# A change to a kernel

A Trainium2 kernel in raw Bass. Each change is traced through the code before it is run; then its result is given, and at the end why.

## The reference

~~~python
import math
import jax, jax.numpy as jnp
from jax import lax
import numpy as np
D_MODEL = 1024
BATCH = 1
SEQ = 256
DEPTH = 1
D_MIX = D_MODEL
ATT_HEADS = 8
HEAD_DIM = 64
D_ATT = ATT_HEADS * HEAD_DIM
CONV_GROUPS = 8
D_CONV = D_MIX - D_ATT
CONV_WIDTH = 31
Q_BLOCK = 128
N_EXPERTS = 32
TOP_K = 4
D_FF = 1024
SWIGLU_LIMIT = 7.0
SWIGLU_ALPHA = 1.702
RMS_EPS = 1e-6
LN_EPS = 1e-5
MASK_VALUE = -1e30
D_IN = 3 * D_ATT + ATT_HEADS + 2 * D_CONV
kernel_name = "hybrid_fox_conformer_moe_layer"
def rmsnorm(x, g):
    xf = x.astype(jnp.float32)
    y = xf * lax.rsqrt(jnp.mean(xf * xf, axis=-1, keepdims=True) + RMS_EPS)
    return (y * g.astype(jnp.float32)).astype(x.dtype)
def layernorm(x, g, b):
    xf = x.astype(jnp.float32)
    mu = jnp.mean(xf, axis=-1, keepdims=True)
    var = jnp.mean(jnp.square(xf - mu), axis=-1, keepdims=True)
    y = (xf - mu) * lax.rsqrt(var + LN_EPS)
    return (y * g.astype(jnp.float32) + b.astype(jnp.float32)).astype(x.dtype)
def forgetting_attention(q, k, v, log_f):
    B, H, T, Dh = q.shape
    scale = 1.0 / math.sqrt(Dh)
    c = lax.cumsum(log_f, axis=2)
    k_pos = jnp.arange(T)
    n_blocks = T // Q_BLOCK
    def one_block(i):
        start = i * Q_BLOCK
        q_blk = lax.dynamic_slice_in_dim(q, start, Q_BLOCK, axis=2)
        c_blk = lax.dynamic_slice_in_dim(c, start, Q_BLOCK, axis=2)
        s = jnp.einsum('bhqd,bhkd->bhqk', q_blk, k).astype(jnp.float32) * scale
        s = s + c_blk[..., :, None] - c[..., None, :]
        q_pos = start + jnp.arange(Q_BLOCK)
        causal = k_pos[None, :] <= q_pos[:, None]
        s = jnp.where(causal, s, MASK_VALUE)
        p = jax.nn.softmax(s, axis=-1).astype(v.dtype)
        return jnp.einsum('bhqk,bhkd->bhqd', p, v)
    o = lax.map(one_block, jnp.arange(n_blocks))
    o = jnp.transpose(o, (1, 0, 3, 2, 4))
    return o.reshape(B, T, H * Dh)
def conformer_conv(glu_in, w_dw, b_dw, ln_g, ln_b):
    a, g = jnp.split(glu_in, 2, axis=-1)
    u = a * jax.nn.sigmoid(g)
    y = lax.conv_general_dilated(
        u, w_dw[:, None, :], window_strides=(1,),
        padding=[(CONV_WIDTH - 1, 0)],
        dimension_numbers=('NWC', 'WIO', 'NWC'),
        feature_group_count=D_CONV) + b_dw
    y = layernorm(y, ln_g, ln_b)
    return jax.nn.silu(y)
def moe_ffn(x, w_router, b_router, w_gu, b_gu, w_down, b_down):
    logits = (x @ w_router + b_router).astype(jnp.float32)
    top_vals, top_idx = lax.top_k(logits, TOP_K)
    top_w = jax.nn.softmax(top_vals, axis=-1)
    gates = jnp.sum(jax.nn.one_hot(top_idx, N_EXPERTS, dtype=jnp.float32)
                    * top_w[..., None], axis=1).astype(x.dtype)
    def expert(acc, params):
        wgu_e, bgu_e, wd_e, bd_e, gate_e = params
        h = x @ wgu_e + bgu_e
        hg, hu = h[:, :D_FF], h[:, D_FF:]
        hg = jnp.minimum(hg, SWIGLU_LIMIT)
        hu = jnp.clip(hu, -SWIGLU_LIMIT, SWIGLU_LIMIT)
        act = (hu + 1.0) * (hg * jax.nn.sigmoid(SWIGLU_ALPHA * hg))
        y = act @ wd_e + bd_e
        return acc + gate_e[:, None] * y, None
    acc0 = jnp.zeros_like(x)
    out, _ = lax.scan(expert, acc0, (w_gu, b_gu, w_down, b_down, gates.T))
    return out
def setup_inputs(seed: int = 0) -> dict:
    key = jax.random.key(seed)
    ks = jax.random.split(key, 20)
    f32 = jnp.float32
    nrm = lambda k, shape, s: jax.random.normal(k, shape, f32) * s
    return {
        "x": nrm(ks[0], (BATCH, SEQ, D_MODEL), 1.0),
        "norm_mix_g": 1.0 + nrm(ks[1], (D_MODEL,), 0.02),
        "w_in": nrm(ks[2], (D_MODEL, D_IN), D_MODEL ** -0.5),
        "b_f": jax.random.uniform(ks[3], (ATT_HEADS,), f32, 1.0, 5.0),
        "b_glu": nrm(ks[4], (2 * D_CONV,), 0.02),
        "w_dw": nrm(ks[5], (CONV_WIDTH, D_CONV), CONV_WIDTH ** -0.5),
        "b_dw": nrm(ks[6], (D_CONV,), 0.02),
        "ln_g": 1.0 + nrm(ks[7], (D_CONV,), 0.02),
        "ln_b": nrm(ks[8], (D_CONV,), 0.02),
        "w_out": nrm(ks[9], (D_MIX, D_MODEL), D_MIX ** -0.5),
        "norm_ffn_g": 1.0 + nrm(ks[10], (D_MODEL,), 0.02),
        "w_router": nrm(ks[11], (D_MODEL, N_EXPERTS), D_MODEL ** -0.5),
        "b_router": nrm(ks[12], (N_EXPERTS,), 0.01),
        "w_gu": nrm(ks[13], (N_EXPERTS, D_MODEL, 2 * D_FF), D_MODEL ** -0.5),
        "b_gu": nrm(ks[14], (N_EXPERTS, 2 * D_FF), 0.02),
        "w_down": nrm(ks[15], (N_EXPERTS, D_FF, D_MODEL), D_FF ** -0.5),
        "b_down": nrm(ks[16], (N_EXPERTS, D_MODEL), 0.02),
        "norm_final_g": 1.0 + nrm(ks[17], (D_MODEL,), 0.02),
    }
def reference(x, norm_mix_g, w_in, b_f, b_glu, w_dw, b_dw, ln_g, ln_b, w_out,
              norm_ffn_g, w_router, b_router, w_gu, b_gu, w_down, b_down,
              norm_final_g):
    B, T, D = x.shape
    h = x
    for _ in range(DEPTH):
        xn = rmsnorm(h, norm_mix_g)
        proj = xn @ w_in
        o0 = 0
        q = proj[..., o0:o0 + D_ATT]; o0 += D_ATT
        k = proj[..., o0:o0 + D_ATT]; o0 += D_ATT
        v = proj[..., o0:o0 + D_ATT]; o0 += D_ATT
        f_logit = proj[..., o0:o0 + ATT_HEADS]; o0 += ATT_HEADS
        glu_in = proj[..., o0:o0 + 2 * D_CONV] + b_glu
        heads = lambda t: jnp.transpose(t.reshape(B, T, ATT_HEADS, HEAD_DIM), (0, 2, 1, 3))
        log_f = jax.nn.log_sigmoid((f_logit + b_f).astype(jnp.float32))
        log_f = jnp.transpose(log_f, (0, 2, 1))
        att_o = forgetting_attention(heads(q), heads(k), heads(v), log_f)
        conv_o = conformer_conv(glu_in, w_dw, b_dw, ln_g, ln_b)
        mixed = jnp.concatenate([att_o, conv_o], axis=-1)
        h = h + mixed @ w_out
        hn = rmsnorm(h, norm_ffn_g).reshape(B * T, D)
        h = h + moe_ffn(hn, w_router, b_router, w_gu, b_gu, w_down, b_down).reshape(B, T, D)
    return rmsnorm(h, norm_final_g)
_drawn_inputs = setup_inputs
def setup_inputs(seed=0):
    import zlib
    import numpy as np
    out = dict(_drawn_inputs(seed))
    spreads = {}
    factors = {'b_gu': 5.555, 'b_down': 6.379, 'norm_final_g': 2.869}
    for name, (base, spread) in spreads.items():
        noise = np.random.default_rng([zlib.crc32(name.encode()), seed]).standard_normal(out[name].shape)
        drawn = base * np.exp(spread * noise) if base else spread * noise
        out[name] = __import__('jax').numpy.asarray(drawn.astype(out[name].dtype))
    for name, factor in factors.items():
        out[name] = (out[name] * factor).astype(out[name].dtype)
    return out
~~~

## The kernel

This version passes the check below. Parts that the changes do not touch are left out, as marked.

~~~python
from contextlib import ExitStack
import concourse.bass as bass
import numpy as np
from concourse import mybir
F32 = mybir.dt.float32
BF16 = mybir.dt.bfloat16
I32 = mybir.dt.int32
U32 = mybir.dt.uint32
ALU = mybir.AluOpType
ACT = mybir.ActivationFunctionType
AX = mybir.AxisListType
P = 128
# ... lines 13 to 16 left out
RMS_EPS = 1e-6
# ... lines 18 to 21 left out
CAP = 64
def hybrid_layer(nc, x, norm_mix_g, w_in, b_f, b_glu, w_dw, b_dw, ln_g, ln_b, w_out, norm_ffn_g,
                 w_router, b_router, w_gu, b_gu, w_down, b_down, norm_final_g, out):
    _, SEQ, D = x.shape
    HEADS = b_f.shape[0]
    D_CONV = b_dw.shape[0]
    D_ATT = D - D_CONV
    DH = D_ATT // HEADS
    TAPS = w_dw.shape[0]
    E = w_router.shape[1]
    D_FF = w_down.shape[1]
    TB = SEQ // P
    KB = D // P
    CB = D_CONV // P
    FB = D_FF // P
    HALF = D // 2
# ... lines 38 to 50 left out
    LOOP_FROM = E % UNROLL
# ... lines 52 to 61 left out
    with ExitStack() as ctx:
        def sb(name, shape, dt):
            return ctx.enter_context(nc.sbuf_tensor(name, shape, dt))
        def sem(name):
            return ctx.enter_context(nc.semaphore(name))
# ... lines 67 to 70 left out
        region_m = sb("region_m", [P, 4224], F32)
        CONV_Y, T1_PARTS = 2176, 1536
        x_sb = region_q[:, :].rearrange("p (t d) -> p t d", t=TB)
        q_aug = region_q[:, :].rearrange("p (h t) -> p h t", h=HEADS)
        hn = region_q[:, :].rearrange("p (t d) -> p t d", t=TB)
        gate_h, sig_h, up_h = (region_q[:, 512 * n:512 * (n + 1)] for n in range(3))
        result = hn
        xn = region_k[:, :].rearrange("p (t d) -> p t d", t=TB)
        k_aug = region_k[:, :].rearrange("p (h t) -> p h t", h=HEADS)
        h_t = region_k[:, :].rearrange("p (k t) -> p k t", k=KB)
# ... lines 81 to 84 left out
        act_t_flat, y_sb, scatter_flat = (region_x[:, 512 * n:512 * (n + 1)] for n in (1, 2, 3))
        act_t = act_t_flat.rearrange("p (j n) -> p j n", j=4)
        scatter_sb = scatter_flat.rearrange("p (j n) -> p j n", j=4)
# ... lines 88 to 96 left out
        final_gain = region_m[:, CONV_Y + 1024:CONV_Y + 2048]
# ... lines 98 to 107 left out
        ident = sb("ident", [P, P], F32)
# ... lines 109 to 120 left out
        wr_sb = sb("wr_sb", [P, KB, E], F32)
        br_row = sb("br_row", [P, E], F32)
        stat = sb("stat", [P, 16], F32)
        spare = sb("spare", [P, 3 * SEQ], F32)
        ln_s = spare[:, SEQ:3 * SEQ].rearrange("p (n t) -> p n t", n=2)
        logits_t = spare[0:E, 0:SEQ]
# ... lines 127 to 130 left out
        logits = sb("logits", [P, TB, E], F32)
# ... lines 132 to 143 left out
        select = sb("select", [P, TB, CAP], BF16)
        weighted = sb("weighted", [P, TB, 3 * CAP], F32)
        resid = ctx.enter_context(nc.psum_tensor("resid", [P, TB, D], F32))
        work = ctx.enter_context(nc.psum_tensor("work", [P, 4, 512], F32))
        GATE_BANK, UP_BANK, TURN_BANK, OUT_BANK = range(4)
# ... lines 149 to 152 left out
        x_again_in, bdown_in, decay_in, result_out = sem("x_again_in"), sem("bdown_in"), sem("decay_in"), sem("result_out")
# ... lines 154 to 163 left out
        ln_step, normed, swish_sig, conv_ready = sem("ln_step"), sem("normed"), sem("swish_sig"), sem("conv_ready")
        scores_done, max_step, max_ready, exp_done, sum_step, probs_ready = sem("scores_done"), sem("max_step"), sem("max_ready"), sem("exp_done"), sem("sum_step"), sem("probs_ready")
        probs_turned, probs_t_ready, att_done, att_copied = sem("probs_turned"), sem("probs_t_ready"), sem("att_done"), sem("att_copied")
        conv_added, h_done, h_copied, h_squared, h_mean, h_root, h_scale = sem("conv_added"), sem("h_done"), sem("h_copied"), sem("h_squared"), sem("h_mean"), sem("h_root"), sem("h_scale")
        h1_copied, h_turned, ht_ready = sem("h1_copied"), sem("h_turned"), sem("ht_ready")
        part_act, part_dve, part_pool = sem("part_act"), sem("part_dve"), sem("part_pool")
        logits_done, logits_t_ready, logits_turned = sem("logits_done"), sem("logits_t_ready"), sem("logits_turned")
        top_step, top_diff, top_exp, gates_ready, chosen_ready = sem("top_step"), sem("top_diff"), sem("top_exp"), sem("gates_ready"), sem("chosen_ready")
        places_done, gates_turned, gates_t_ready, place_ready, over_ready = sem("places_done"), sem("gates_turned"), sem("gates_t_ready"), sem("place_ready"), sem("over_ready")
        select_ready, gathered, tok_t_ready = sem("select_ready"), sem("gathered"), sem("tok_t_ready")
        weighted_ready, weighted_turned, scatter_ready = sem("weighted_ready"), sem("weighted_turned"), sem("scatter_ready")
        gate_clamped, up_clamped, sig_ready, glu_ready, act_ready = sem("gate_clamped"), sem("up_clamped"), sem("sig_ready"), sem("glu_ready"), sem("act_ready")
        act_turned, act_t_ready, y_ready, scattered = sem("act_turned"), sem("act_t_ready"), sem("y_ready"), sem("scattered")
# ... lines 177 to 184 stand in the diff
            s = first_slot(name)
            view = ring[:, s * SLOT:(s + 2) * SLOT]
            return view.rearrange("p (k n) -> p k n", k=4 if name.startswith("out") else KB)
        def chunk(s):
# ... lines 189 to 191 left out
        def experts(eng, one, peel=0):
            first = LOOP_FROM + peel
            for e in range(first):
                one(e, e, 0)
            with eng.Fori(0, LOOPS - peel // UNROLL) as turn:
                for u in range(UNROLL):
                    one(turn * UNROLL + (first + u), first + u, turn)
        def extras(eng, one):
            eng.wait_ge(over_ready, 1)
            total = eng.value_load(over_all[0:1, 0:1], min_val=0, max_val=E)
            with eng.If(total > 0):
                with eng.Fori(0, E) as e:
                    more = eng.value_load(over[0:1, 0, bass.ds(e, 1)], min_val=0, max_val=1)
                    before = eng.value_load(over[0:1, 1, bass.ds(e, 1)], min_val=0, max_val=E)
                    with eng.If(more > 0):
                        with eng.Fori(0, SEQ // CAP - 1) as r:
                            one(e, r + 1, before * (SEQ // CAP - 1) + r)
            return total
        block = ctx.enter_context(nc.Block())
        @block.sync
        def _(sp):
            for t in range(TB):
                sp.dma_start(x_sb[:, t, :], x[0, t * P:(t + 1) * P, :]).then_inc(x_in[t], 16)
            at = 0
            for vec, n in ((norm_mix_g, KB), (b_glu, 2 * CB), (b_dw, CB), (ln_g, CB), (ln_b, CB), (norm_ffn_g, KB)):
                sp.dma_start(vec_rows[at:at + n, :], vec.rearrange("(a p) -> a p", p=P)).then_inc(vecs_in, 16)
                at += n
            sp.dma_start(dw_rows, w_dw).then_inc(dw_in, 16)
            for name in PIECES:
                s = first_slot(name)
                if name.startswith("out"):
                    first = D_ATT if name == "out_conv" else 0
                    src = w_out[first:first + HALF, :].rearrange("(k p) n -> p k n", p=P)
# ... lines 225 to 227 left out
                sp.dma_start(piece(name), src).then_inc(slot_full[s], 16)
                if name == "glu_g":
                    src = b_gu.rearrange("(e g) (u h n) -> g u e h n", g=2, u=2, h=2)
                    for part in range(3):
                        for g in range(2):
                            for u in range(2):
                                c = (2 * g + u) * HALF
                                sp.dma_start(bgu_raw[32 * part:32 * part + 32, c:c + HALF], src[g, u]).then_inc(bgu_in, 16)
            released = {"glu_a": (proj_done, 5), "glu_g": (proj_done, 5), "q": (proj_done, 7), "k": (proj_done, 9),
                        "v": (proj_done, 11), "out_conv": (conv_added, 1), "out_att": (h_done, 3)}
            last_use = {ROWS_SLOT: ((vecs_turned, 1),), DECAY_SLOT: ((decay_in, 32), (count_ready, 1)),
                        BGU_SLOT: ((bgu_cast, 4),), X_SLOT: ((x_added, 1),), SLOTS - 1: ((logits_done, TB),)}
            def load_chunk(e, i, s):
                if i < UP_CHUNKS:
                    sp.dma_start(chunk(s), w_gu[e, i * P:(i + 1) * P, :]).then_inc(slot_full[s], 16)
                else:
                    j = 2 * (i - UP_CHUNKS)
                    src = w_down[e, j * P:(j + 2) * P, :].rearrange("(b p) n -> p b n", p=P)
                    sp.dma_start(chunk(s).rearrange("p (b n) -> p b n", b=2), src).then_inc(slot_full[s], 16)
            def expert(e, k, turn):
                for i in range(CHUNKS):
                    number = CHUNKS * k + i
                    if number >= SLOTS:
                        sp.wait_ge(slots_used, turn * (UNROLL * CHUNKS) + number - SLOTS + 1)
                    elif number in last_use:
                        for used in last_use[number]:
                            sp.wait_ge(*used)
                    elif number >= FIRST_PIECE:
                        sp.wait_ge(*released[PIECES[(number - FIRST_PIECE) // 2]])
                    load_chunk(e, i, slot_of(k, i))
            experts(sp, expert, peel=UNROLL)
            def extra(e, r, o):
                sp.wait_ge(slots_used, o * CHUNKS + CHUNKS * E)
# ... lines 261 to 270 stand in the diff
            pool.wait_ge(ident_step, 1)
            nc.gpsimd.affine_select(out=ident[:, :], in_=ident[:, :], compare_op=ALU.not_equal, fill=1.0,
                                    base=0, pattern=[[-1, P]], channel_multiplier=1).then_inc(ident_ready, 1)
            nc.gpsimd.memset(u_pad[:, :, 0:PAD], 0.0).then_inc(pads_ready, 1)
# ... lines 275 to 288 left out
            nc.gpsimd.iota(count_i, pattern=[[1, SEQ]], base=1, channel_multiplier=0).then_inc(count_step, 1)
# ... lines 290 to 305 left out
            def glu(c):
                pool.wait_ge(proj_copied, c + 2)
                nc.gpsimd.tensor_tensor(u_pad[:, c, PAD:PAD + SEQ], u_pad[:, c, PAD:PAD + SEQ], conv_y[:, c, :], ALU.mult)\
# ... lines 309 to 329 left out
            def third_part(t):
                pool.wait_ge(part_act, 2 * t + 2)
                nc.gpsimd.tensor_tensor(hn_parts[t][:, 2, :], hn[:, t, :], hn_parts[t][:, 1, :], ALU.subtract).then_inc(part_pool, 1)
# ... lines 333 to 337 left out
        def _(act):
            act.dma_start(wf_sb[:, :, :], w_in[:, F_COL:F_COL + HEADS].rearrange("(k p) n -> p k n", p=P)).then_inc(wf_in, 16)
            act.dma_start(bf_col[:, :], b_f.rearrange("(a b) -> a b", b=1)).then_inc(bf_in, 16)
            def mean_square(src, junk, into, done):
                nc.scalar.activation(junk, src, ACT.Square, accum_out=into).then_inc(done, 1)
            act.wait_ge(ident_ready, 1)
            nc.scalar.activation(stat[:, 15:16], ident[:, 0:1], ACT.Sqrt)
            for t in range(TB):
# ... lines 346 to 348 left out
                nc.scalar.activation(stat[:, 4 + t:5 + t], stat[:, 2 + t:3 + t], ACT.Sqrt).then_inc(x_root, 1)
            act.wait_ge(vecs_turned, 1)
            nc.scalar.activation(cols[:, :], work[:, 3, 0:36], ACT.Copy).then_inc(cols_ready, 1)
            nc.scalar.activation(dw_cols[:, :, :], work[:, 3, 64:64 + 32 * CB].rearrange("p (c j) -> p c j", c=CB)[:, :, 0:TAPS],
                                 ACT.Copy).then_inc(cols_ready, 1)
            act.dma_start(wr_sb[:, :, :], w_router.rearrange("(k p) n -> p k n", p=P)).then_inc(router_in, 16)
            act.dma_start(br_row[:, :], b_router.partition_broadcast(P)).then_inc(router_in, 16)
            act.wait_ge(proj_done, 1)
            act.wait_ge(bf_in, 16)
            nc.scalar.activation(fg[:, 0, :], work[0:HEADS, 0, 0:SEQ], ACT.Identity, bias=bf_col[:, :]).then_inc(proj_copied, 1)
# ... lines 359 to 365 left out
            for c in range(CB):
# ... lines 367 to 374 left out
                nc.scalar.activation(conv_odd[:, c, :], u_pad[:, c, 1:1 + SEQ], ACT.Copy, scale=dw_cols[:, c, 1:2]).then_inc(taps_started, 1)
                if c == 1:
                    act.wait_ge(bgu_in, 16 * 12)
                    nc.scalar.activation(flat[0:96, :], bgu_raw[0:96, :], ACT.Copy).then_inc(bgu_cast, 1)
# ... lines 379 to 382 left out
            for rows, rests in ((slice(32, 64), 1), (slice(64, 96), 2)):
                act.wait_ge(bgu_rest, rests)
                nc.scalar.activation(flat[rows, :], bgu_raw[rows, :], ACT.Copy).then_inc(bgu_cast, 1)
            def split_heads(n):
                dst, first = (q_aug if n < 8 else k_aug), 4 * (n % 2)
# ... lines 388 to 396 left out
            nc.scalar.activation(flat[64:96, :], bgu_raw[64:96, :], ACT.Copy).then_inc(bgu_cast, 1)
# ... lines 398 to 401 left out
            def copy_values(n):
                act.wait_ge(proj_done, n)
                nc.scalar.activation(v_sb[:, n - 10, :], work[:, BANK_OF[n], :], ACT.Copy).then_inc(proj_copied, 1)
# ... lines 405 to 419 left out
            def copy_output(qb):
                act.wait_ge(att_done, 2 if qb == 0 else len(GROUPS))
                nc.scalar.activation(att_y[:, :, qb * P:(qb + 1) * P], work[:, O_BANK, :].rearrange("p (k t) -> p k t", k=4),
                                     ACT.Copy).then_inc(att_copied, 1)
            exps(0)
            act.wait_ge(var_ready, 1)
            nc.scalar.activation(ln_s[:, 1, :], ln_s[:, 0, :], ACT.Sqrt).then_inc(root_ready, 1)
# ... lines 427 to 431 left out
            done.then_inc(swish_sig, 1)
            copy_values(11)
            exps(2)
            exps(3)
# ... lines 436 to 456 stand in the diff
                    nc.scalar.activation(hn_parts[t][:, 0, :], resid[:, t, :], ACT.Copy, scale=stat[:, 14 + t:15 + t]).then_inc(part_act, 1)
                else:
                    act.wait_ge(part_dve, t + 1)
# ... lines 460 to 480 stand in the diff
            act.wait_ge(top_diff, 1)
            nc.scalar.activation(top_w[:, 1, :, :], top_w[:, 0, :, :], ACT.Exp).then_inc(top_exp, 1)
            act.wait_ge(gates_turned, 1)
            act.wait_ge(moe_zeroed, 2)
            nc.scalar.activation(gates_t[0:E, :], work[0:E, TURN_BANK, 0:SEQ], ACT.Copy).then_inc(gates_t_ready, 1)
            def expert_pass(n, is_first=False):
                act.wait_ge(gate_clamped, n + 1)
                nc.scalar.activation(sig_h, gate_h, ACT.Sigmoid, scale=SWIGLU_ALPHA).then_inc(sig_ready, 1)
                act.wait_ge(act_turned, n + 1)
# ... lines 490 to 496 stand in the diff
            experts(act, lambda e, k, turn: expert_pass(e, is_first=(k == 0)))
# ... lines 498 to 513 stand in the diff
            for t in range(TB):
                inv_rms(t, stat[:, t:t + 1], (stat[:, 2 + t:3 + t], stat[:, 4 + t:5 + t]), stat[:, 6 + t:7 + t],
                        x_squared, x_mean, x_root, x_scale)
                V.tensor_scalar(xn[:, t, :], x_sb[:, t, :], stat[:, 6 + t:7 + t], None, ALU.mult).then_inc(xn_ready, 1)
            dve.wait_ge(cols_ready, 1)
            for n in range(4):
                t, g = n // 2, n % 2
                dve.wait_ge(xn_turned, n + 1)
                V.tensor_tensor(xn_t[:, 4 * g:4 * g + 4, t * P:(t + 1) * P], work[:, n, :].rearrange("p (k t) -> p k t", k=4),
                                cols[:, G_MIX + 4 * g:G_MIX + 4 * g + 4].unsqueeze(2).to_broadcast([P, 4, P]),
                                ALU.mult).then_inc(xnt_ready, 1)
            dve.wait_ge(proj_copied, 1)
            V.scalar_tensor_tensor(fg[:, 1, :], fg[:, 0, :], -1.0, fg[:, 0, :], ALU.mult, ALU.min).then_inc(fg_step, 1)
            dve.wait_ge(decay_exp, 1)
            V.tensor_scalar(fg[:, 3, :], fg[:, 2, :], 1.0, None, ALU.add).then_inc(fg_step, 1)
# ... lines 529 to 532 left out
            V.tensor_tensor_scan(fg[:, 4, :], fg[:, 1, :], fg[:, 5, :], 0.0, ALU.mult, ALU.add).then_inc(fg_step, 1)
            dve.wait_ge(fg_step, 5)
            V.tensor_scalar(fg[:, 2, :], fg[:, 4, :], 1.0 / SCALE, None, ALU.mult).then_inc(decay_ready, 1)
            V.tensor_scalar(fg[:, 3, :], fg[:, 4, :], -1.0 / SCALE, None, ALU.mult).then_inc(decay_ready, 1)
            FIRST = 2
            OPS = TAPS - FIRST + 1
            with dve.Fori(0, CB) as c:
                dve.wait_ge(taps_started, FIRST * c + FIRST)
                for j in range(FIRST, TAPS):
# ... lines 542 to 544 left out
                    V.scalar_tensor_tensor(acc, u_pad[:, c, j:j + SEQ], dw_cols[:, c, j:j + 1], acc, ALU.mult, ALU.add)\
                        .then_inc(tap_done, 1)
                dve.wait_ge(tap_done, c * OPS + OPS - 1)
                V.tensor_tensor(conv_y[:, c, :], conv_y[:, c, :], conv_odd[:, c, :], ALU.add).then_inc(tap_done, 1)
            dve.wait_ge(mean_done, 1)
            V.tensor_tensor(conv_y, conv_y, work[:, MEAN_BANK, 0:SEQ].unsqueeze(1).to_broadcast([P, CB, SEQ]), ALU.subtract)\
# ... lines 551 to 560 left out
            def normalise(g):
# ... lines 562 to 565 left out
                V.reciprocal(asum[:, g, 0:n], asum[:, g, 0:n]).then_inc(sum_step, 1)
# ... lines 567 to 578 left out
            V.tensor_scalar(ln_s[:, 0, :], work[:, VAR_BANK, 0:SEQ], LN_EPS, None, ALU.add).then_inc(var_ready, 1)
            normalise(0)
            dve.wait_ge(root_ready, 1)
            V.reciprocal(ln_s[:, 0, :], ln_s[:, 1, :]).then_inc(ln_step, 1)
            dve.wait_ge(ln_step, 1)
            V.tensor_tensor(conv_y, conv_y, ln_s[:, 0, :].unsqueeze(1).to_broadcast([P, CB, SEQ]), ALU.mult)\
# ... lines 585 to 589 left out
            for c in range(CB):
                V.tensor_scalar(conv_y[:, c, :], conv_y[:, c, :], cols[:, LN_G + c:LN_G + c + 1],
                                cols[:, LN_B + c:LN_B + c + 1], ALU.mult, ALU.add).then_inc(ln_step, 1)
            dve.wait_ge(ln_step, 1 + CB)
            V.tensor_tensor(conv_y, conv_y, ln_tmp, ALU.mult).then_inc(conv_ready, 1)
# ... lines 595 to 603 left out
            def then(ins):
                steps[0] += 1
                ins.then_inc(top_step, 1)
                dve.wait_ge(top_step, steps[0])
            dve.wait_ge(count_ready, 3)
            then(V.tensor_scalar(expert_no[:, :], count[:, 0:E], -1.0, None, ALU.add))
            dve.wait_ge(router_in, 32)
            def copy_h_turned(t, g):
                dve.wait_ge(h_turned, 2 * t + g + 1)
# ... lines 613 to 628 stand in the diff
                then(V.tensor_copy(top_i[:, t, :], top8_i[:, t, 0:TOP_K]))
                then(V.tensor_tensor(onehot[:, 0, t, :, :], expert_no[:, :].unsqueeze(1).to_broadcast([P, TOP_K, E]),
                                     top_i[:, t, :].unsqueeze(2).to_broadcast([P, TOP_K, E]), ALU.is_equal))
                then(V.tensor_reduce(chosen[:, t, :], onehot[:, 0, t, :, :].rearrange("p k e -> p e k"), AX.X, ALU.add))
                V.tensor_copy(chosen_b[:, t, :], chosen[:, t, :]).then_inc(chosen_ready, 1)
            dve.wait_ge(h_done, 1)
# ... lines 635 to 647 stand in the diff
                            ALU.mult).then_inc(place_ready, 1)
            dve.wait_ge(place_ready, 1)
            def select_tokens(e, r, g):
                dve.wait_ge(gathered, g)
                for t in range(TB):
                    done = V.tensor_scalar(select[:, t, :], count[:, bass.ds(r * CAP, CAP)], place[:, t, bass.ds(e, 1)], None,
                                           ALU.is_equal)
                done.then_inc(select_ready, 1)
            def weigh_tokens(e, r, n, is_first=False):
                if not is_first:
                    dve.wait_ge(weighted_turned, n)
                for t in range(TB):
                    done = V.tensor_scalar(weighted[:, t, CAP:2 * CAP], count[:, bass.ds(r * CAP, CAP)],
                                           place[:, t, bass.ds(e, 1)], gates[:, t, bass.ds(e, 1)], ALU.is_equal, ALU.mult)
                done.then_inc(weighted_ready, 1)
            def expert_pass(n):
                dve.wait_ge(slots_used, n * CHUNKS + UP_CHUNKS)
                V.tensor_scalar(gate_h, work[:, GATE_BANK, :], SWIGLU_LIMIT, None, ALU.min).then_inc(gate_clamped, 1)
                V.tensor_scalar(up_h, work[:, UP_BANK, :], SWIGLU_LIMIT, -SWIGLU_LIMIT, ALU.min, ALU.max).then_inc(up_clamped, 1)
                dve.wait_ge(gate_clamped, n + 1)
                dve.wait_ge(sig_ready, n + 1)
                V.tensor_tensor(sig_h, sig_h, gate_h, ALU.mult).then_inc(glu_ready, 1)
                dve.wait_ge(glu_ready, n + 1)
                dve.wait_ge(up_clamped, n + 1)
                V.scalar_tensor_tensor(up_h, up_h, 1.0, sig_h, ALU.add, ALU.mult).then_inc(act_ready, 1)
            def copy_tokens(g):
                dve.wait_ge(gathered, g + 1)
                V.tensor_tensor(tok_t, work[:, OUT_BANK, :].rearrange("p (k c) -> p k c", k=KB),
                                cols[:, G_FFN:G_FFN + KB].unsqueeze(2).to_broadcast([P, KB, CAP]), ALU.mult).then_inc(tok_t_ready, 1)
# ... lines 677 to 681 left out
            then(V.reduce_sum(top_s[:, 0, :], top_w[:, 1, :, :], AX.X))
            then(V.reciprocal(top_s[:, 1, :], top_s[:, 0, :]))
            then(V.tensor_tensor(top_w[:, 2, :, :], top_w[:, 1, :, :], top_s[:, 1, :].unsqueeze(2).to_broadcast([P, TB, TOP_K]),
                                 ALU.mult))
            for t in range(TB):
                then(V.tensor_tensor(onehot[:, 1, t, :, :], onehot[:, 0, t, :, :],
                                     top_w[:, 2, t, :].unsqueeze(2).to_broadcast([P, TOP_K, E]), ALU.mult))
            V.tensor_reduce(gates[:, :, :], onehot[:, 1, :, :, :].rearrange("p t k e -> p t e k"), AX.X, ALU.add)\
                .then_inc(gates_ready, 1)
            dve.wait_ge(gates_ready, 1)
            then(V.tensor_scalar(over_f[:, 0, :], work[0:1, TURN_BANK, TB * E:TB * E + E], float(CAP), None, ALU.is_gt))
            then(V.memset(over_f[:, 3, :], 1.0))
            then(V.tensor_tensor_scan(over_f[:, 1, :], over_f[:, 3, :], over_f[:, 0, :], 0.0, ALU.mult, ALU.add))
            then(V.tensor_tensor(over_f[:, 2, :], over_f[:, 1, :], over_f[:, 0, :], ALU.subtract))
            then(V.tensor_copy(over[:, 0, :], over_f[:, 0, :]))
            then(V.tensor_copy(over[:, 1, :], over_f[:, 2, :]))
            V.tensor_copy(over_all[:, :], over_f[:, 1, E - 1:E]).then_inc(over_ready, 1)
            def expert(e, k, turn):
                weigh_tokens(e, 0, e, is_first=(k == 0))
# ... lines 701 to 705 left out
                select_tokens(e, r, o + (E + 1))
                copy_tokens(o + (E + 1))
                weigh_tokens(e, r, o + E)
                expert_pass(o + E)
# ... lines 710 to 719 stand in the diff
                return nc.tensor.matmul(out_, lhsT, rhs, start=start, stop=stop, skip_group_check=True)
            def keep_warm(n, out_):
                for _ in range(n):
                    mm(out_, ident[:, :], ident[:, :], True, True)
            pe.wait_ge(ident_ready, 1)
            keep_warm(10, resid[:, 0, 0:P])
            def turn_normed(n):
                t, g = n // 2, n % 2
                pe.wait_ge(xn_ready, t + 1)
                for j in range(4):
                    last = nc.tensor.transpose(work[:, n, j * P:(j + 1) * P], xn[:, t, (4 * g + j) * P:(4 * g + j + 1) * P], ident[:, :])
# ... lines 731 to 734 left out
            nc.tensor.transpose(work[:, 3, 0:36], vec_rows, ident[0:36, 0:36])
            pe.wait_ge(dw_in, 16)
            for c in range(CB):
                last = nc.tensor.transpose(work[:, 3, 64 + 32 * c:64 + 32 * c + TAPS], dw_rows[:, c * P:(c + 1) * P],
                                           ident[0:TAPS, 0:TAPS])
# ... lines 740 to 745 left out
            def columns(bank, at, name, c):
                for kb in range(KB):
                    last = mm(work[:, bank, at:at + SEQ], piece(name)[:, kb, c * P:(c + 1) * P], xn_t[:, kb, :], kb == 0, kb == KB - 1)
                return last
            keep_warm(4, resid[:, 0, 0:P])
            pe.wait_ge(xnt_ready, 4)
            pe.wait_ge(wf_in, 16)
            for kb in range(KB):
                last = mm(work[0:HEADS, 0, 0:SEQ], wf_sb[:, kb, :], xn_t[:, kb, :], kb == 0, kb == KB - 1)
# ... lines 755 to 759 left out
            for c in range(CB):
# ... lines 761 to 764 left out
                columns(BANK_OF[2 + c], SEQ, "glu_g", c).then_inc(proj_done, 1)
# ... lines 766 to 822 left out
            def project(name, t, h):
                for kb in range(4):
                    last = mm(resid[:, t, h * HALF:(h + 1) * HALF],
                              (conv_y if name == "out_conv" else att_y)[:, kb, t * P:(t + 1) * P],
                              piece(name)[:, kb, h * HALF:(h + 1) * HALF], False, False)
                return last
# ... lines 829 to 844 left out
            fill = [("out_conv", 0, 0), ("out_conv", 0, 1), ("out_att", 0, 0), ("out_att", 0, 1),
                    ("out_conv", 1, 0), ("out_conv", 1, 1)]
            pe.wait_ge(conv_ready, 1)
            arrived("out_conv")
            arrived("out_att")
            def fill_in(count_):
                for _ in range(count_):
                    name, t, h = fill.pop(0)
                    if (name, t, h) == ("out_att", 0, 0):
                        pe.wait_ge(att_copied, 1)
                    last = project(name, t, h)
                    if (name, t, h) == ("out_att", 0, 1):
                        last.then_inc(h_done, 1)
# ... lines 858 to 874 left out
            def turn_h(t, g):
                if t == 0:
                    pe.wait_ge(h_copied, 1)
                    pe.wait_ge(exp_done, len(GROUPS))
                else:
                    pe.wait_ge(h1_copied, g + 1)
                    if g > 0:
                        pe.wait_ge(ht_ready, 1)
                for j in range(4):
                    last = nc.tensor.transpose(work[:, HT_BANKS[t][g], j * P:(j + 1) * P], hn[:, t, (4 * g + j) * P:(4 * g + j + 1) * P],
                                               ident[:, :])
# ... lines 886 to 919 stand in the diff
                    mm(work[:, TURN_BANK, t * E:(t + 1) * E], (upto if s == t else ones_b)[:, :], chosen_b[:, s, :], s == 0, s == t)
            for s in range(TB):
                last = mm(work[0:1, TURN_BANK, TB * E:TB * E + E], ones_b[:, 0:1], chosen_b[:, s, :], s == 0, s == TB - 1)
            last.then_inc(places_done, 1)
            def gather(g):
                pe.wait_ge(select_ready, g + 1)
                for kb in range(KB):
                    for n in range(3 * TB):
                        last = mm(work[:, OUT_BANK, kb * CAP:(kb + 1) * CAP], hn_parts[n // 3][:, n % 3, kb * P:(kb + 1) * P],
                                  select[:, n // 3, :], n == 0, n == 3 * TB - 1)
                last.then_inc(gathered, 1)
            def turn_gates():
                pe.wait_ge(gates_ready, 1)
                pe.wait_ge(over_ready, 1)
                for t in range(TB):
                    last = nc.tensor.transpose(work[0:E, TURN_BANK, t * P:(t + 1) * P], gates[:, t, :], ident[:, :])
                last.then_inc(gates_turned, 1)
            def add_bdown():
                pe.wait_ge(bdown_in, 16)
                pe.wait_ge(gates_t_ready, 1)
                for t in range(TB):
                    for h in range(2):
                        mm(resid[:, t, h * HALF:(h + 1) * HALF], gates_t[:, t * P:(t + 1) * P], bdown_sb[:, h * HALF:(h + 1) * HALF], False, False)
            def scatter(n, t):
                if t == 0:
# ... lines 945 to 952 stand in the diff
                for bank in (GATE_BANK, UP_BANK):
                    mm(work[:, bank, :], bias_sel[:, e // 2, :], bgu_parts[:, e % 2, bank * 512:(bank + 1) * 512], True, False)
                pe.wait_ge(tok_t_ready, g + 1)
                for kb in range(KB):
                    if is_first and kb == KB // 2:
                        turn_gates()
                    arrived_chunk(kb)
                    w = chunk(slot(kb))
                    for bank in (GATE_BANK, UP_BANK):
                        for h in range(2):
# ... lines 963 to 970 stand in the diff
                        else:
                            pe.wait_ge(scatter_ready, n)
                        pe.wait_ge(weighted_ready, n + 1)
                        for h in range(2):
                            for t in range(TB):
                                last = nc.tensor.transpose(work[:, TURN_BANK, (h * TB + t) * P:(h * TB + t + 1) * P],
                                                           weighted[:, t, (1 - h) * CAP:(1 - h) * CAP + P], ident[:, :])
                        last.then_inc(weighted_turned, 1)
                if next_g is not None:
                    if not is_first:
                        pe.wait_ge(y_ready, n)
# ... lines 982 to 987 stand in the diff
                last.then_inc(act_turned, 1)
                pe.wait_ge(act_t_ready, n + 1)
                if next_g is not None:
                    pe.wait_ge(tok_t_ready, next_g + 1)
                for m in range(DOWN_CHUNKS):
                    arrived_chunk(UP_CHUNKS + m)
                    w = chunk(slot(UP_CHUNKS + m))
                    for b in range(2):
                        f = 2 * m + b
                        lhsT = act_t[:, f % 4, (f // 4) * CAP:(f // 4 + 1) * CAP]
                        for h in range(2):
# ... lines 999 to 1005 stand in the diff
            pe.wait_ge(bgu_cast, 4)
            experts(pe, lambda e, k, turn: expert_pass(e, e, e, e + 1, lambda i: slot_arrived(k, i, turn), lambda i: slot_of(k, i),
                                                       is_first=(k == 0)))
            for t in range(TB):
                scatter(E - 1, t)
            def extra(e, r, o):
# ... lines 1012 to 1014 left out
                for t in range(TB):
                    scatter(o + E, t)
# ... lines 1017 to 1019 left out
def kernel(**inputs):
# ... lines 1021 to 1028 left out
    result = nc.dram_tensor("result", inputs["x"].shape, F32, kind="ExternalOutput").ap()
    hybrid_layer(nc, *args, result)
    return run_bass_kernel_spmd(nc, [arrays], core_ids=[0]).results[0]["result"]
~~~

## The check

Each version is built for the chip and then run in the instruction-level simulator with its race detector on. The run must end, and the outputs must be finite and agree with the reference within bounds. A version can fail by a data race, a semaphore race, a deadlock, NaN or inf, wrong values, a read of memory that it has not written, or a refusal by the build. The simulator fills memory that was never written with NaN and refuses most reads of bytes that still belong to an earlier tile.

## Change 1, to the kernel above

~~~diff
--- before.py
+++ after.py
@@ -177,8 +177,9 @@
         o_squared, o_mean, o_root, o_scale, result_ready = sem("o_squared"), sem("o_mean"), sem("o_root"), sem("o_scale"), sem("result_ready")
         BANK_OF = {n: (n - 1) % 4 for n in range(1, 10)} | {10: 1, 11: 3}
         MEAN_BANK = VAR_BANK = 0
+        HALVES = 2 * TB
         HT_BANKS = ((1, 2), (0, 1))
-        LOGITS_BANK, CHOICE_BANK = 3, 2
+        LOGITS_BANKS, CHOICE_BANKS = (3, 2), (0, 1)
         def first_slot(name):
             return FIRST_PIECE + 2 * PIECES.index(name)
         def piece(name):
@@ -261,10 +262,11 @@
                 for i in range(CHUNKS):
                     load_chunk(e, i, slot_of(E, i))
             extras(sp, extra)
-            for t in range(TB):
-                sp.wait_ge(result_ready, t + 1)
-                sp.dma_start(out[0, t * P:(t + 1) * P, :], result[:, t, :]).then_inc(result_out, 16)
-            sp.wait_ge(result_out, 16 * TB)
+            for n in range(HALVES):
+                t, half = n // 2, slice(n % 2 * HALF, (n % 2 + 1) * HALF)
+                sp.wait_ge(result_ready, n + 1)
+                sp.dma_start(out[0, t * P:(t + 1) * P, half], result[:, t, half]).then_inc(result_out, 16)
+            sp.wait_ge(result_out, 16 * HALVES)
         @block.gpsimd
         def _(pool):
             nc.gpsimd.memset(ident[:, :], 0.0).then_inc(ident_step, 1)
@@ -436,21 +438,17 @@
             copy_output(0)
             for g in range(4, len(GROUPS)):
                 exps(g)
-            def square_h(t):
-                if t == 0:
-                    act.wait_ge(h_copied, 1)
-                    act.wait_ge(conv_ready, 1)
-                else:
-                    act.wait_ge(h1_copied, 2)
-                mean_square(hn[:, t, :], region_m[:, 1024:2048] if t == 0 else region_m[:, T1_PARTS:T1_PARTS + 1024],
-                            stat[:, 8 + t:9 + t], h_squared)
             def root_h(t):
-                act.wait_ge(h_mean, t + 1)
+                act.wait_ge(h_mean, 1 if t == 0 else 3)
                 nc.scalar.activation(stat[:, 12 + t:13 + t], stat[:, 10 + t:11 + t], ACT.Sqrt).then_inc(h_root, 1)
             def copy_h1(half):
                 act.wait_ge(h_done, 2 + half)
                 nc.scalar.activation(hn[:, 1, half * HALF:(half + 1) * HALF], resid[:, 1, half * HALF:(half + 1) * HALF],
                                      ACT.Copy).then_inc(h1_copied, 1)
+                act.wait_ge(h1_copied, half + 1)
+                at = T1_PARTS + half * HALF
+                mean_square(hn[:, 1, half * HALF:(half + 1) * HALF], region_m[:, at:at + HALF], (stat[:, 9:10], stat[:, 0:1])[half],
+                            h_squared)
             def cast_part(t, n):
                 if n == 0:
                     act.wait_ge(h_scale, t + 1)
@@ -460,21 +458,22 @@
                     nc.scalar.activation(hn_parts[t][:, 1, :], hn[:, t, :], ACT.Copy).then_inc(part_act, 1)
             def copy_logits(t):
                 act.wait_ge(logits_done, t + 1)
-                nc.scalar.activation(logits_t[:, t * P:(t + 1) * P], work[0:E, 3, t * P:(t + 1) * P], ACT.Copy)\
+                nc.scalar.activation(logits_t[:, t * P:(t + 1) * P], work[0:E, LOGITS_BANKS[t], 0:P], ACT.Copy)\
                     .then_inc(logits_t_ready, 1)
-            square_h(0)
+            act.wait_ge(h_copied, 1)
+            act.wait_ge(conv_ready, 1)
+            mean_square(hn[:, 0, :], region_m[:, 1024:2048], stat[:, 8:9], h_squared)
             copy_output(1)
             act.wait_ge(moe_zeroed, 1)
             act.dma_start(bdown_sb[0:E, :], b_down).then_inc(bdown_in, 16)
             root_h(0)
             cast_part(0, 0)
+            cast_part(0, 1)
             copy_h1(0)
-            copy_logits(0)
-            cast_part(0, 1)
             copy_h1(1)
-            square_h(1)
             root_h(1)
             cast_part(1, 0)
+            copy_logits(0)
             copy_logits(1)
             cast_part(1, 1)
             act.dma_start(final_gain, norm_final_g.partition_broadcast(P)).then_inc(final_gain_in, 16)
@@ -490,7 +489,7 @@
                 nc.scalar.activation(act_t_flat, work[:, GATE_BANK, :], ACT.Copy).then_inc(act_t_ready, 1)
                 act.wait_ge(weighted_turned, n + 1)
                 if not is_first:
-                    act.wait_ge(scattered, n * TB)
+                    act.wait_ge(scattered, n * HALVES)
                 nc.scalar.activation(scatter_flat, work[:, TURN_BANK, :], ACT.Copy).then_inc(scatter_ready, 1)
                 act.wait_ge(slots_used, n * CHUNKS + CHUNKS)
                 nc.scalar.activation(y_sb, work[:, OUT_BANK, :], ACT.Copy).then_inc(y_ready, 1)
@@ -498,16 +497,28 @@
             total = extras(act, lambda e, r, o: expert_pass(o + E))
             nc.scalar.activation(stat[:, 15:16], stat[:, 14:15], ACT.Sqrt).then_inc(o_root, 1)
             for t in range(TB):
-                act.wait_ge(scattered, total * (TB * (SEQ // CAP - 1)) + (TB * (E - 1) + t + 1))
-                mean_square(resid[:, t, :], work[:, GATE_BANK:UP_BANK + 1, :].rearrange("p b n -> p (b n)"), stat[:, t:t + 1], o_squared)
-                act.wait_ge(o_mean, t + 1)
-                nc.scalar.activation(stat[:, 4 + t:5 + t], stat[:, 2 + t:3 + t], ACT.Sqrt).then_inc(o_root, 1)
+                for h in range(2):
+                    act.wait_ge(scattered, total * (HALVES * (SEQ // CAP - 1)) + (HALVES * (E - 1) + 2 * t + h + 1))
+                    mean_square(resid[:, t, h * HALF:(h + 1) * HALF], work[:, GATE_BANK + h, :],
+                                stat[:, 2 * t + h:2 * t + h + 1], o_squared)
+                act.wait_ge(o_mean, 2 * t + 2)
+                nc.scalar.activation(stat[:, 8 + t:9 + t], stat[:, 6 + t:7 + t], ACT.Sqrt).then_inc(o_root, 1)
         @block.vector
         def _(dve):
             V = nc.vector
             def inv_rms(n, src, mid, into, squared_sem, mean_sem, root_sem, scale_sem, roots_before=0):
                 dve.wait_ge(squared_sem, n + 1)
                 V.tensor_scalar(mid[0], src, 1.0 / D, RMS_EPS, ALU.mult, ALU.add).then_inc(mean_sem, 1)
+                dve.wait_ge(root_sem, n + 1 + roots_before)
+                V.reciprocal(into, mid[1]).then_inc(scale_sem, 1)
+                dve.wait_ge(scale_sem, n + 1)
+            def inv_rms_of_halves(n, squared_before, first, second, partial, mid, into, squared_sem, mean_sem, root_sem, scale_sem,
+                                  roots_before=0):
+                dve.wait_ge(squared_sem, squared_before + 1)
+                V.tensor_scalar(partial, first, 1.0 / D, RMS_EPS, ALU.mult, ALU.add).then_inc(mean_sem, 1)
+                dve.wait_ge(mean_sem, squared_before + 1)
+                dve.wait_ge(squared_sem, squared_before + 2)
+                V.tensor_scalar(mid[0], second, 1.0 / D, partial, ALU.mult, ALU.add).then_inc(mean_sem, 1)
                 dve.wait_ge(root_sem, n + 1 + roots_before)
                 V.reciprocal(into, mid[1]).then_inc(scale_sem, 1)
                 dve.wait_ge(scale_sem, n + 1)
@@ -613,16 +624,13 @@
                 V.tensor_tensor(h_t[:, 4 * g:4 * g + 4, t * P:(t + 1) * P], work[:, HT_BANKS[t][g], :].rearrange("p (k t) -> p k t", k=4),
                                 cols[:, G_FFN + 4 * g:G_FFN + 4 * g + 4].unsqueeze(2).to_broadcast([P, 4, P]),
                                 ALU.mult).then_inc(ht_ready, 1)
-            def scale_h(t):
-                inv_rms(t, stat[:, 8 + t:9 + t], (stat[:, 10 + t:11 + t], stat[:, 12 + t:13 + t]), stat[:, 14 + t:15 + t],
-                        h_squared, h_mean, h_root, h_scale)
             def less_first_part(t):
                 dve.wait_ge(part_act, 2 * t + 1)
                 V.scalar_tensor_tensor(hn[:, t, :], resid[:, t, :], stat[:, 14 + t:15 + t], hn_parts[t][:, 0, :],
                                        ALU.mult, ALU.subtract).then_inc(part_dve, 1)
             def choose(t):
                 dve.wait_ge(logits_turned, t + 1)
-                then(V.scalar_tensor_tensor(logits[:, t, :], work[:, CHOICE_BANK, t * E:(t + 1) * E], stat[:, 14 + t:15 + t], br_row[:, :],
+                then(V.scalar_tensor_tensor(logits[:, t, :], work[:, CHOICE_BANKS[t], 0:E], stat[:, 14 + t:15 + t], br_row[:, :],
                                             ALU.mult, ALU.add))
                 then(V.max(out=top8[:, t, :], in_=logits[:, t, :]))
                 then(V.max_index(out=top8_i[:, t, :], in_max=top8[:, t, :], in_values=logits[:, t, :]))
@@ -635,13 +643,14 @@
             V.tensor_copy(hn[:, 0, :], resid[:, 0, :]).then_inc(h_copied, 1)
             copy_h_turned(0, 0)
             copy_h_turned(0, 1)
-            scale_h(0)
+            inv_rms(0, stat[:, 8:9], (stat[:, 10:11], stat[:, 12:13]), stat[:, 14:15], h_squared, h_mean, h_root, h_scale)
             less_first_part(0)
             copy_h_turned(1, 0)
+            inv_rms_of_halves(1, 1, stat[:, 9:10], stat[:, 0:1], stat[:, 1:2], (stat[:, 11:12], stat[:, 13:14]), stat[:, 15:16],
+                              h_squared, h_mean, h_root, h_scale)
+            copy_h_turned(1, 1)
+            less_first_part(1)
             choose(0)
-            copy_h_turned(1, 1)
-            scale_h(1)
-            less_first_part(1)
             choose(1)
             dve.wait_ge(places_done, 1)
             V.tensor_tensor(place[:, :, 0:E], work[:, TURN_BANK, 0:TB * E].rearrange("p (t e) -> p t e", t=TB), chosen[:, :, :],
@@ -710,10 +719,13 @@
             extras(dve, extra)
             dve.wait_ge(final_gain_in, 16)
             for t in range(TB):
-                inv_rms(t, stat[:, t:t + 1], (stat[:, 2 + t:3 + t], stat[:, 4 + t:5 + t]), stat[:, 6 + t:7 + t],
-                        o_squared, o_mean, o_root, o_scale, roots_before=1)
-                V.scalar_tensor_tensor(result[:, t, :], resid[:, t, :], stat[:, 6 + t:7 + t], final_gain,
-                                       ALU.mult, ALU.mult).then_inc(result_ready, 1)
+                inv_rms_of_halves(t, 2 * t, stat[:, 2 * t:2 * t + 1], stat[:, 2 * t + 1:2 * t + 2], stat[:, 4 + t:5 + t],
+                                  (stat[:, 6 + t:7 + t], stat[:, 8 + t:9 + t]), stat[:, 10 + t:11 + t],
+                                  o_squared, o_mean, o_root, o_scale, roots_before=1)
+                for h in range(2):
+                    half = slice(h * HALF, (h + 1) * HALF)
+                    V.scalar_tensor_tensor(result[:, t, half], resid[:, t, half], stat[:, 10 + t:11 + t], final_gain[:, half],
+                                           ALU.mult, ALU.mult).then_inc(result_ready, 1)
         @block.tensor
         def _(pe):
             def mm(out_, lhsT, rhs, start, stop):
@@ -886,34 +898,33 @@
                 last.then_inc(h_turned, 1)
             def route(t, blocks):
                 for kb in blocks:
-                    last = mm(work[0:E, LOGITS_BANK, t * P:(t + 1) * P], wr_sb[:, kb, :], h_t[:, kb, t * P:(t + 1) * P],
+                    last = mm(work[0:E, LOGITS_BANKS[t], 0:P], wr_sb[:, kb, :], h_t[:, kb, t * P:(t + 1) * P],
                               kb == 0, kb == KB - 1)
                 return last
             def turn_logits(t):
                 pe.wait_ge(logits_t_ready, t + 1)
-                if t > 0:
-                    pe.wait_ge(chosen_ready, t)
-                nc.tensor.transpose(work[:, CHOICE_BANK, t * E:(t + 1) * E], logits_t[:, t * P:(t + 1) * P], ident[0:E, 0:E])\
+                nc.tensor.transpose(work[:, CHOICE_BANKS[t], 0:E], logits_t[:, t * P:(t + 1) * P], ident[0:E, 0:E])\
                     .then_inc(logits_turned, 1)
             turn_h(0, 0)
             turn_h(0, 1)
             fill_in(1)
             pe.wait_ge(att_copied, 2)
             project("out_att", 1, 0).then_inc(h_done, 1)
+            project("out_att", 1, 1).then_inc(h_done, 1)
+            turn_h(1, 0)
             pe.wait_ge(router_in, 32)
             pe.wait_ge(ht_ready, 2)
             pe.wait_ge(probs_t_ready, len(GROUPS))
-            route(0, range(KB)).then_inc(logits_done, 1)
-            turn_h(1, 0)
-            turn_logits(0)
-            project("out_att", 1, 1).then_inc(h_done, 1)
+            route(0, range(0, KB // 2))
+            turn_h(1, 1)
+            route(0, range(KB // 2, KB)).then_inc(logits_done, 1)
             pe.wait_ge(ht_ready, 3)
             route(1, range(0, KB // 2))
-            turn_h(1, 1)
+            turn_logits(0)
             pe.wait_ge(ht_ready, 4)
             route(1, range(KB // 2, KB)).then_inc(logits_done, 1)
             turn_logits(1)
-            keep_warm(12, work[:, GATE_BANK, 0:P])
+            keep_warm(12, work[:, LOGITS_BANKS[0], 0:P])
             pe.wait_ge(chosen_ready, TB)
             for t in range(TB):
                 for s in range(t + 1):
@@ -945,8 +956,7 @@
                     pe.wait_ge(scatter_ready, n + 1)
                     pe.wait_ge(y_ready, n + 1)
                 for h in range(2):
-                    last = mm(resid[:, t, h * HALF:(h + 1) * HALF], scatter_sb[:, h * TB + t, :], y_sb, False, False)
-                last.then_inc(scattered, 1)
+                    mm(resid[:, t, h * HALF:(h + 1) * HALF], scatter_sb[:, h * TB + t, :], y_sb, False, False).then_inc(scattered, 1)
             def slot_arrived(k, i, turn):
                 pe.wait_ge(slot_full[slot_of(k, i)], turn * (16 * ROUNDS) + 16 * uses_of(k, i))
             def expert_pass(e, n, g, next_g, arrived_chunk, slot, is_first=False):
@@ -963,8 +973,8 @@
                             c = bank * D_FF + h * HALF
                             last = mm(work[CAP * h:CAP * (h + 1), bank, :], tok_t[:, kb, :], w[:, c:c + HALF], False, kb == KB - 1)
                     last.then_inc(slots_used, 1)
-                    if kb < TB and next_g is not None and not is_first:
-                        scatter(n - 1, kb)
+                    if kb == 0 and next_g is not None and not is_first:
+                        scatter(n - 1, 0)
                     if kb == KB - 2:
                         if is_first:
                             pe.wait_ge(gates_t_ready, 1)
@@ -982,6 +992,8 @@
                     gather(next_g)
                 if is_first:
                     add_bdown()
+                elif next_g is not None:
+                    scatter(n - 1, 1)
                 pe.wait_ge(act_ready, n + 1)
                 for j in range(4):
                     last = nc.tensor.transpose(work[:, GATE_BANK, j * P:(j + 1) * P], up_h[:, j * P:(j + 1) * P], ident[:, :])
@@ -999,7 +1011,7 @@
                             last = mm(work[CAP * h:CAP * (h + 1), OUT_BANK, :], lhsT, w[:, b * D + h * HALF:b * D + (h + 1) * HALF],
                                       f == 0, f == FB - 1)
                     last.then_inc(slots_used, 1)
-            keep_warm(6, work[:, GATE_BANK, 0:P])
+            keep_warm(0, work[:, LOGITS_BANKS[0], 0:P])
             pe.wait_ge(part_pool, TB)
             gather(0)
             pe.wait_ge(bias_sel_ready, 3)
~~~

### Trace

1. Hunks in order.
- Constants: `HALVES = 2 * TB` = 4, `LOGITS_BANKS = (3, 2)`, `CHOICE_BANKS = (0, 1)`.
- SP: four half-row output DMAs on `result_ready` 1..4, final wait `result_out` 64.
- ACT routing: `square_h` goes, squares of token block 1 move into `copy_h1` by halves (stat columns 9 and 0, junk in `region_m` from 1536), `root_h(1)` waits `h_mean` 3, `copy_logits` reads a bank per t, and the order changes.
- ACT experts: `scattered` threshold becomes `n * HALVES`. ACT tail: squares per half.
- DVE: new `inv_rms_of_halves`, `choose` per bank, reordered calls, results per half.
- PE: routing reordered, `chosen_ready` wait removed, keep_warm in bank 3, `scatter` increments per half, `scatter(n-1, 1)` moved later, last keep_warm is 0.

2. Output. DVE makes one `result_ready` per half in the order (0,0),(0,1),(1,0),(1,1), and n = 0..3 maps to `t = n // 2` and the same half. Four DMAs share `result_out`, but only the complete 64 is awaited, so no partial count is trusted.

3. Squares in `copy_h1`. `h1_copied` is waited before `hn[:, 1, half]` is read, so same-engine read-after-write is covered. Junk is 1536:2048 for half 0 and 2048:2560 for half 1. Does the second overwrite live data? `CONV_Y` is 2176, and four 256-wide rows of conv_y fit 2176:3200 (`final_gain` starts there). `project("out_conv", ...)` reads conv_y. The `fill` entries for out_conv precede `project("out_att", 1, 0)`, and half 1 waits `h_done` 3. The Trainium skill's TensorE page says matmuls complete in program order, so those reads are finished. Overlap with the first junk (1024:2048) is also ordered: `root_h(0)` waited `h_mean` 1, which DVE raises after `h_squared` 1. `cast_part(1, 0)` comes after `root_h(1)`, hence after `h_squared` 3.

4. Semaphore counts for `inv_rms_of_halves(1, 1, ...)`. Waits `h_squared` 2, raises `h_mean` to 2, waits 2, waits `h_squared` 3, raises to 3. ACT waits 3, raises `h_root` to 2, and DVE waits `1 + 1`. Final, t=0: `o_squared` 1, `o_mean` 1, `o_squared` 2, `o_mean` 2; ACT waits 2. t=1: 3, 3, 4, 4; ACT waits 4. `o_root` is 1 from the table warm-up, so n + 2 matches. The formula gives second/D + (first/D + eps), which is correct. The mixed immediate and [P,1] scalar are fp32 in SBUF, all starting at partition 0.

5. Stat columns. In routing, ACT writes column 0, last read by DVE for block 0 of x, far upstream of `h_done`. Column 1 is rewritten by DVE. In the tail: squares 0..3, partials 4,5, means 6,7, roots 8,9, scales 10,11, all disjoint. ACT rewrites columns 0 and 1 long after `h_mean` 3. Column 15 is used by the tail's warm-up Sqrt after the expert passes, beyond `choose(1)`.

6. Deadlock in routing. PE: turn_h(0,*), projects (1,0) and (1,1), turn_h(1,0) on `h1_copied` 1, half of route(0), turn_h(1,1) on `h1_copied` 2, `logits_done` 1, `ht_ready` 3, half of route(1), turn_logits(0). ACT: root_h(0), cast(0,0), cast(0,1), copy_h1 twice, root_h(1), cast(1,0), copy_logits(0). cast(0,1) waits `part_dve` 1, which needs only `part_act` 1. root_h(1) needs DVE past `copy_h_turned(1, 0)`, fed by turn_h(1,0). DVE then needs `h_turned` 4, available before PE waits on logits, and `part_act` 3, which ACT gives before copy_logits. No cycle.

7. Overwrites of hn. `less_first_part(1)` writes `hn[:, 1, :]` after copy_h_turned(1,1) (both PE turns complete) and after `h_squared` 3. For t=0 the order is unchanged.

8. PSUM banks. turn_h(1,0) writes bank 0 before the `probs_t_ready` wait, which used to precede it. Can a reader remain? Scores are finished by `exp_done` len(GROUPS) in turn_h(0,*). Output reads are finished by `att_copied` 2. That in turn needs `att_done` len(GROUPS), whose matmuls consume the turned probabilities. The probability-turn bank and those waits are left out, so this link is an inference from dataflow.
- Bank 0: choice(0) follows the `ht_ready` 3 wait.
- Bank 1: turn_h(1,1) follows `ht_ready` 2; choice(1) follows `ht_ready` 4.
- Bank 2: route(1) follows `ht_ready` 2, 3.
- Bank 3: route(0) follows `probs_t_ready`.
The interruption of route(0) by turn_h(1,1) is in bank 1, so bank 3 keeps its bits. The interruption of route(1) by turn_logits(0) is in bank 0, while the group is in bank 2.

9. Removed `chosen_ready` wait. It guarded the DVE read of the shared choice bank. Now PE writes bank 1 while DVE reads bank 0. keep_warm(12) writes bank 3, last read by copy_logits(0), which turn_logits(0) awaited. Place matmuls use bank 2 after `logits_t_ready` 2. Expert bias matmuls use banks 0 and 1 after `chosen_ready` TB, so both choice reads are over.

10. Scatter, n=0: none; `add_bdown` runs. n=1: scatter(0,0) at kb 0 gives `scattered` 2, scatter(0,1) after gather gives 4. ACT, before rewriting `scatter_flat`, waits 1*4. PE issues scatter(0,1) before its `act_ready` wait, while ACT reaches that wait only after `act_turned`; no cycle. `y_sb` is rewritten later on ACT, hence past the same wait. Middle n=16: waits 64, and 16 passes have been scattered. TURN_BANK transposes at kb 6 read only `weighted`, and wait `scatter_ready` n. Last main pass 31: waits 124; the trailing scatters give 128.

11. Extras. `next_g` is None there, so neither in-pass scatter runs; each ends with two scatters. n = o + 32 waits 4*(o+32), met by the earlier passes. The tail threshold is total*12 + 124 + 2t + h + 1, reaching total*12 + 128 at the end, equal to the real count.

12. Tail banks. ACT reads resid by half while PE may write the next half: each half is 512 fp32, one whole bank. Junk goes to banks 0 and 1; t=1 reuse follows `o_mean` 2, so the earlier writes are complete. DVE reads block 0 of resid after `o_squared` 2, while ACT reads block 1's banks. gate_h and up_h in region_q are consumed by then.

13. Nothing found breaks. The riskiest new access is turn_h(1,0) into bank 0 ahead of the `probs_t_ready` wait, closed by `pe.wait_ge(att_copied, 2)` together with exp_done. Next is the delayed scatter(n-1, 1), closed by `act.wait_ge(scattered, n * HALVES)`. The forecast is a pass.

Verdict before the run: it passes the check (chance of passing: 88 in 100).

### Result

The version passed the check.

## Why change 1 passed

A near version gave wrong values:

~~~text
output 0 (1, 256, 1024): relative error 4.149e-01 (under 2e-2 is asked for); farthest at (0, 207, 459): 17.655574798583984 for 11.669571876525879
~~~

From that version to this one:

~~~diff
--- before.py
+++ after.py
@@ -503,5 +503,5 @@
                                 stat[:, 2 * t + h:2 * t + h + 1], o_squared)
                 act.wait_ge(o_mean, 2 * t + 2)
-                nc.scalar.activation(stat[:, 8 + t:9 + t], stat[:, 4 + t:5 + t], ACT.Sqrt).then_inc(o_root, 1)
+                nc.scalar.activation(stat[:, 8 + t:9 + t], stat[:, 6 + t:7 + t], ACT.Sqrt).then_inc(o_root, 1)
         @block.vector
         def _(dve):
@@ -1012,5 +1012,5 @@
                                       f == 0, f == FB - 1)
                     last.then_inc(slots_used, 1)
-            keep_warm(6, work[:, LOGITS_BANKS[0], 0:P])
+            keep_warm(0, work[:, LOGITS_BANKS[0], 0:P])
             pe.wait_ge(part_pool, TB)
             gather(0)
~~~

The easiest place to break is the new two-stage mean in the tail. `inv_rms_of_halves` first writes first/D + eps into the partial column, `stat[:, 4 + t:5 + t]`. It then adds second/D and writes the full mean into `stat[:, 6 + t:7 + t]`. ACT must take the root of the full mean: `nc.scalar.activation(stat[:, 8 + t:9 + t], stat[:, 6 + t:7 + t], ACT.Sqrt)`, after `act.wait_ge(o_mean, 2 * t + 2)`, which both stages have then met.

The near version read `4 + t` there. That column is written and ordered, so no race or unwritten read arises; only the value is wrong. It holds about half of the mean square, so the root is short by about the square root of 2 and the output is about 1.41 times too large. The message's relative error of 4.149e-01 fits 0.414. The worst element's ratio, 17.66/11.67 = 1.51, also fits a row whose first half holds a little less than half of the energy. The rule that decides comes from the code: RMS normalisation divides by the root of the mean over all D columns.

On a chip. No chip run of this version is shown, and a pass in the simulator leaves that open.

The trace in hindsight. The forecast was right. Steps 4 and 5 decided the point that the near version broke: the sum second/D + (first/D + eps), and partials 4,5 kept apart from means 6,7 and roots 8,9. The trace did not name reading the partial as a risk. Step 8 rested on left-out attention lines for bank 0 and said so. Step 11's "`next_g` is None there" also rested on left-out lines, without saying so. The run met no race or deadlock in the new order on the simulator; whether its input entered `extras` is not printed.

To carry over. When a reduction is split into a partial and a full result, check that the consumer's operand is the full column as well as that its semaphore count covers both stages; an ordered read of the partial raises no race.
